# A change to a kernel

A Trainium2 kernel in Tile for eight cores. Each change is traced through the code before it is run; then its result is given, and at the end why.

## The inputs

From the reference program:

~~~python
D_MODEL = 1024
BATCH = 1
SEQ = 512
DEPTH = 2
N_MEM = 256
HEAD_DIM = 64
MIX_WIDTH = D_MODEL
MEM_HEADS = 4
MEM_WIDTH = MEM_HEADS * HEAD_DIM
MAIN_WIDTH = MIX_WIDTH - MEM_WIDTH
SB_HEADS = MAIN_WIDTH // HEAD_DIM
CONV_WIDTH = 3
D_FF = -(-8 * D_MODEL // (3 * 256)) * 256
N_A_LAYERS = DEPTH // 2
N_B_LAYERS = DEPTH - N_A_LAYERS
BLOCK_Q = 128
EPS = 1e-6
kernel_name = "shortconv_stickbreaking_yoco_hybrid"
_drawn_inputs = setup_float32
def setup_float32(seed: int = 0) -> dict:
    key = jax.random.key(0)
    ks = jax.random.split(key, 16)
    f32 = jnp.float32
    def nrm(k, shape, fan_in):
        return jax.random.normal(k, shape, f32) * (fan_in ** -0.5)
    def gain(k, shape):
        return jnp.ones(shape, f32) + 0.02 * jax.random.normal(k, shape, f32)
    x = jax.random.normal(ks[0], (BATCH, SEQ, D_MODEL), f32)
    mem = jax.random.normal(ks[1], (BATCH, N_MEM, D_MODEL), f32)
    return {
        "x": x,
        "mem": mem,
        "mix_norm": gain(ks[2], (DEPTH, D_MODEL)),
        "a_in": nrm(ks[3], (N_A_LAYERS, D_MODEL, 3 * MAIN_WIDTH + MEM_WIDTH), D_MODEL),
        "conv_w": nrm(ks[4], (N_A_LAYERS, CONV_WIDTH, MAIN_WIDTH), CONV_WIDTH),
        "b_in": nrm(ks[5], (N_B_LAYERS, D_MODEL, MAIN_WIDTH + MEM_WIDTH), D_MODEL),
        "kv_norm": gain(ks[6], (D_MODEL,)),
        "w_kv_shared": nrm(ks[7], (D_MODEL, 2 * MAIN_WIDTH), D_MODEL),
        "w_mem_kv": nrm(ks[8], (DEPTH, D_MODEL, 2 * MEM_WIDTH), D_MODEL),
        "w_o": nrm(ks[9], (DEPTH, MIX_WIDTH, D_MODEL), MIX_WIDTH),
        "ffn_norm": gain(ks[10], (DEPTH, D_MODEL)),
        "w_gate": nrm(ks[11], (DEPTH, D_MODEL, D_FF), D_MODEL),
        "w_up": nrm(ks[12], (DEPTH, D_MODEL, D_FF), D_MODEL),
        "w_down": nrm(ks[13], (DEPTH, D_FF, D_MODEL), D_FF),
        "mem_norm": gain(ks[14], (D_MODEL,)),
        "final_norm": gain(ks[15], (D_MODEL,)),
    }
def setup_float32(seed=0):
    import zlib
    import numpy as np
    out = dict(_drawn_inputs(seed))
    spreads = {}
    factors = {'kv_norm': 19.279, 'ffn_norm': 3.429, 'mem_norm': 8.0, 'final_norm': 8.218}
    for name, (base, spread) in spreads.items():
        noise = np.random.default_rng([zlib.crc32(name.encode()), seed]).standard_normal(out[name].shape)
        drawn = base * np.exp(spread * noise) if base else spread * noise
        out[name] = __import__('jax').numpy.asarray(drawn.astype(out[name].dtype))
    for name, factor in factors.items():
        out[name] = (out[name] * factor).astype(out[name].dtype)
    return out
def setup_inputs():
    return {k: jnp.asarray(v).astype(jnp.bfloat16) for k, v in setup_float32(0).items()}
~~~

## The kernel

This version passes the check below. Parts that the changes do not touch are left out, as marked.

~~~python
import numpy as np
import ml_dtypes
import concourse.bass as bass
from concourse import mybir
F32 = mybir.dt.float32
BF = mybir.dt.bfloat16
HF = mybir.dt.float16
ACT = mybir.ActivationFunctionType
ALU = mybir.AluOpType
AX = mybir.AxisListType
CORES = ("core_a", "core_b", "hbm")
EPS = 1e-6
FW = (128, 128, 96)
def input_shard_spec():
    return {
        "x": (None, None, CORES),
        "mem": (None, None, CORES),
        "mix_norm": (None, CORES),
        "kv_norm": (CORES,),
        "ffn_norm": (None, CORES),
        "mem_norm": (CORES,),
        "final_norm": (CORES,),
# ... lines 23 to 31 left out
        par = c % 2
# ... lines 33 to 41 left out
def kview(ap):
    return ap.rearrange("(k p) f -> p k f", p=128)
def kernel(tc, ins, outs):
    nc = tc.nc
    E = mybir.EngineType
    pid = nc.sync.partition_id()
    pidP = nc.tensor.partition_id()
    pidA = nc.scalar.partition_id()
    table = nc.inline_tensor(_consts(), name="ctable")
# ... lines 51 to 53 left out
def _body(tc, ins, out, sb, pp, table, pid, pidP, pidA):
    nc = tc.nc
    parP = pidP % 2
    PE, DVE, SCA, POOL, SP = nc.tensor, nc.vector, nc.scalar, nc.gpsimd, nc.sync
    mul, add, sub, mx_, mn_ = ALU.mult, ALU.add, ALU.subtract, ALU.max, ALU.min
    def S(shape, dt, name, bufs=1, tag=None):
        return sb.tile(shape, dt, name=name, tag=tag or name, bufs=bufs)
    def P(name, dt=F32, n=512):
        return pp.tile([128, n], dt, name=name, tag="mm", bufs=8)
    def H(h):
        return slice(h * 256, h * 256 + 256)
    def after(inst, dep):
        tc.add_manual_dep(inst.ins, dep.ins.name,
                          mybir.DependencyInfo(mybir.DependencyClass.Sync, mybir.DependencyReason.DATA),
                          reason="load order")
    zer = S([128, 512], BF, "zer")
    DVE.memset(zer[:], 0.0)
    def warm(n, name):
        ps = P("warm_" + name)
        for _ in range(n):
            PE.matmul(ps[:], lhsT=zer[:, 0:128], rhs=zer[:], start=True, stop=True)
# ... lines 75 to 80 left out
    Gb = S([128, 128], BF, "Gb")
# ... lines 82 to 85 left out
    SCA.dma_start(out=ident[:], in_=table[0, :, 0:128])
    SP.dma_start(out=xs[:], in_=ins["x"][0].rearrange("(j p) d -> p j d", p=128))
    SCA.dma_start(out=gr1[0:2, :], in_=ins["mix_norm"][:, :])
    SCA.dma_start(out=gr1[2:3, :], in_=ins["mem_norm"][:].unsqueeze(0))
    SCA.dma_start(out=gr2[3:6, 0:96], in_=ins["conv_w"][0, :, bass.ds(pidA * 96, 96)])
    SCA.dma_start(out=gr2[1:3, :], in_=ins["ffn_norm"][:, :])
    SCA.dma_start(out=gr2[0:1, :], in_=ins["kv_norm"][:].unsqueeze(0))
    parb = S([128, 2], BF, "parb")
    SCA.dma_start(out=parb[:], in_=table[bass.ds(pidA, 1), :, 576:578].rearrange("a p f -> (a p) f"))
# ... lines 95 to 100 left out
    def load_wa(i):
        return SP.dma_start(out=wa[i][:], in_=a_in[:, :, bass.ds(pid * 96 + 768 * i, 96)])
    def load_wmk(l):
        return SP.dma_start(out=wmk[:, :, l, :], in_=kview(ins["w_mem_kv"][l])[:, :, bass.ds(half_pid * 64, 64)])
    def load_wmv(l):
        return SP.dma_start(out=wmv[:, :, l, :], in_=kview(ins["w_mem_kv"][l])[:, :, bass.ds(half_pid * 64 + 256, 64)])
    load_wa(1)
    SP.dma_start(out=ms[:], in_=ins["mem"][0].rearrange("(j p) d -> p j d", p=128))
    SP.dma_start(out=wqm0[:], in_=a_in[:, :, bass.ds(half_pid * 64 + 2304, 64)])
# ... lines 110 to 112 left out
    wg, wu, wd = [], [], []
    def alloc_ffn(l):
        wg.append(S([128, 8, 352], BF, f"wg{l}", tag="wg"))
        wu.append(S([128, 8, 352], BF, f"wu{l}", tag="wu"))
        wd.append((S([128, 8, 2, 128], BF, f"wd{l}_a", tag="wda"), S([96, 8, 128], BF, f"wd{l}_b", tag="wdb")))
    def load_gu(l, kh):
        ks = slice(kh * 4, kh * 4 + 4)
        return (SP.dma_start(out=wg[l][:, ks], in_=kview(ins["w_gate"][l])[:, ks]),
                SP.dma_start(out=wu[l][:, ks], in_=kview(ins["w_up"][l])[:, ks]))
    def load_down(l):
        wdr = ins["w_down"][l].rearrange("(r f) d -> f r d", r=8)
        return [SP.dma_start(out=wd[l][0][:], in_=wdr[0:256].rearrange("(p j) r d -> p r j d", j=2)),
                SP.dma_start(out=wd[l][1][:], in_=wdr[256:352])]
    def ffcols(j):
        return slice(j, 256, 2) if j < 2 else slice(256, 352)
    b_in = kview(ins["b_in"][0])
    wkv = kview(ins["w_kv_shared"][:, :])
    wq = S([128, 8, 192], BF, "wq")
    wk = S([128, 8, 128], BF, "wk")
    wv = S([128, 8, 128], BF, "wv")
    hf = pid * 64 + half_pid * 64
    hs = half_pid * 192 + 128
    xg0t = S([128, 2, 8, 256], HF, "xg0")
    xg0 = [xg0t[:, h] for h in range(2)]
    gg = S([128, 8, 2], F32, "gg")
    mg = S([128, 8, 256], HF, "mg")
    ss0 = S([128, 8, 6], F32, "ss0")
    ym = [S([64, 8, 128], HF, f"ym{h}") for h in range(2)]
    yc = [S([96, 8, 256], HF, f"yc{h}") for h in range(2)]
    xf = [S([128, 8, 256], HF, f"xf{h}") for h in range(2)]
    ssf = [[S([128, 8, 2], F32, f"ssf{l}_{h}") for h in range(2)] for l in range(2)]
    hid = [[S([FW[j], 8, 256], HF, f"hid_{j}{h}") for h in range(2)] for j in range(3)]
    x2gt = S([128, 2, 8, 256], HF, "x2gt")
    x2g = [x2gt[:, h] for h in range(2)]
    ss2 = [S([128, 8, 2], F32, f"ss2{h}") for h in range(2)]
    yat = [S([128, 8, 256], HF, f"yat{h}") for h in range(2)]
    og = xg0
    sso = [S([128, 8, 2], F32, f"sso{h}") for h in range(2)]
    shared = [*xg0, gg, mg, ss0, *ym, *yc, *xf, *ssf[0], *ssf[1], *hid[0], *hid[1], *hid[2], *x2g, *ss2, *yat, *sso]
    def full(t):
        return t if isinstance(t, bass.AP) else t[:]
    hx = S([128, 8], F32, "nhalf")
    POOL.memset(hx[:], -0.5)
    qF = S([128, 512], HF, "qF")
    qS = S([128, 512], HF, "qS")
    POOL.memset(qF[64:128], 0.0)
    POOL.memset(qS[0:64], 0.0)
    with tc.collective(replica_groups=[list(range(8))], shared_outs=[full(t) for t in shared], sems=41) as cc:
        used = [0]
        def gather(dst, src):
            sem = cc.sems[used[0]]
            used[0] += 1
            dst = full(dst)
            n = cc.remote_dma_broadcast_einops(dst, src, remote_sem=sem, repeat="R p f -> S p R f")
            cc.wait_inc(sem, n, acquire=[dst])
        def sumsq(dst, src, tag):
            sq = S([128, 512], BF, "sq_" + tag, bufs=2, tag="sq")
            SCA.activation(sq[:, 0:256], src, ACT.Square)
            def rest():
                ps = P("ssp_" + tag)
                for j in range(2):
                    PE.matmul(ps[:, j:j + 1], lhsT=sq[:, j * 128:(j + 1) * 128], rhs=one, start=True, stop=True)
                sl_ = S([128, 2], F32, "ssl" + tag)
                p = DVE.tensor_copy(sl_[:], ps[:, 0:2])
                gather(dst, sl_[:])
                return p
            return rest
        def rstd(dst, gss, n, tag, inv=None):
            t = S([128, 8], F32, "rs_" + tag, bufs=2, tag="rs")
            DVE.reduce_sum(t[:, 0:n], gss.rearrange("p r n -> p n r"), axis=AX.X)
            t2 = S([128, 8], F32, "rs2_" + tag, bufs=2, tag="rs2")
            DVE.tensor_scalar(t2[:, 0:n], t[:, 0:n], 1.0 / 1024.0, EPS, op0=mul, op1=add)
            if inv is not None:
                DVE.reciprocal(inv, t2[:, 0:n])
            POOL.tensor_tensor(dst, t2[:, 0:n], hx[:, 0:n], op=ALU.pow)
        def bcast(dst, r, n, tag):
            ps = P("bc_" + tag)
            for j in range(n):
                PE.matmul(ps[:, j * 128:(j + 1) * 128], lhsT=r[:, j:j + 1].to_broadcast([128, 128]),
                          rhs=identf[:], start=True, stop=True)
            SCA.activation(dst, ps[:, 0:n * 128], ACT.Copy)
# ... lines 194 to 203 left out
        negT, neg1, maskF, maskS = cst[:, 0:128], cst[:, 128:256], cst[:, 256:384], cst[:, 384:448]
        one = onesb[:]
# ... lines 206 to 233 left out
        SP.dma_start(out=cst[:, 0:448], in_=tab[:, 128:576])
        SP.dma_start(out=wo_main0[:], in_=ins["w_o"][0, 0:768, :].rearrange("(r p) d -> p r d", p=96))
        SP.dma_start(out=wom[0][:], in_=ins["w_o"][0, 768:1024, :].rearrange("(h p) d -> p h d", p=64))
# ... lines 237 to 245 left out
        par = S([128, 2], F32, "par")
# ... lines 247 to 255 left out
        def second_gains():
            ps = P("gc2p", BF, 1024)
            PE.transpose(ps[:, 0:6], gr2[:], ident[0:6, 0:6])
            DVE.tensor_copy(gc2[:], ps[:, 0:6])
            ggl = S([128, 2], F32, "ggl")
            DVE.tensor_copy(ggl[:, 0:1], gc1[:, 1:2])
            DVE.tensor_copy(ggl[:, 1:2], gc2[:, 0:1])
            gather(gg, ggl[:])
        class MemAttn:
            def __init__(s, l):
                s.l, s.st = l, [{}, {}]
            def q(s, i, w, xt):
                ps = s.st[i]["qps"] = P(f"qm{s.l}{i}")
                for k in range(8):
                    PE.matmul(ps[0:64, 0:128], lhsT=w(k), rhs=xt[:, i, k, bass.ds(parP * 128, 128)], start=k == 0, stop=k == 7)
            def select(s, i, r):
                n = f"{s.l}{i}"
                q = s.st[i]["q"] = S([64, 128], HF, "qsel" + n, tag=f"qsel{i}")
                SCA.activation(q[:], s.st[i]["qps"][0:64, 0:128], ACT.Copy)
                t = S([128, 1], F32, "sct" + n)
                sc = s.st[i]["sc"] = S([128, 1], F32, "sc" + n)
                DVE.tensor_scalar(t[:], r[:, 2 * i:2 * i + 1], par8[:, 0:1], None, op0=mul)
                DVE.scalar_tensor_tensor(sc[:], r[:, 2 * i + 1:2 * i + 2], par8[:, 1:2], t[:], op0=mul, op1=add)
            def scores(s, i, kT):
                n = f"{s.l}{i}"
                sp = s.st[i]["s"] = P("msc" + n)
                PE.matmul(sp[:, 0:256], lhsT=s.st[i]["q"][:], rhs=kT[:], start=True, stop=True)
                mx = S([128, 1], F32, "mx" + n)
                DVE.reduce_max(mx[:], sp[:, 0:256], axis=AX.X)
                nb = s.st[i]["nb"] = S([128, 1], F32, "nb" + n)
                DVE.scalar_tensor_tensor(nb[:], mx[:], -1.0, s.st[i]["sc"][:], op0=mul, op1=mul)
            def exps(s, i):
                n = f"{s.l}{i}"
                pe = s.st[i]["pe"] = S([128, 256], F32, "pe" + n, tag=f"pe{i}")
                sm = s.st[i]["sm"] = S([128, 1], F32, "sm" + n)
                SCA.activation(pe[:], s.st[i]["s"][:, 0:256], ACT.Exp, bias=s.st[i]["nb"][:], scale=s.st[i]["sc"][:], accum_out=sm[:])
            def norm(s, i):
                n = f"{s.l}{i}"
                rc = S([128, 1], F32, "rc" + n)
                DVE.reciprocal(rc[:], s.st[i]["sm"][:])
                pn = s.st[i]["pn"] = S([128, 256], HF, "pn" + n, tag=f"pn{i}")
                DVE.tensor_scalar(pn[:], s.st[i]["pe"][:], rc[:], None, op0=mul)
            def transp(s, i, act=False):
                n = f"{s.l}{i}"
                pt = P("pt" + n, HF, 1024)
                for kt in range(2):
                    PE.transpose(pt[:, kt * 128:(kt + 1) * 128], s.st[i]["pn"][:, kt * 128:(kt + 1) * 128], identh[:])
                pT = s.st[i]["pT"] = S([128, 256], HF, "pT" + n, tag=f"pT{i}")
                if act:
                    SCA.activation(pT[:], pt[:, 0:256], ACT.Copy)
                else:
                    DVE.tensor_copy(pT[:], pt[:, 0:256])
            def out(s, i, v, act=False):
                n = f"{s.l}{i}"
                yo = P("yo" + n)
                for kt in range(2):
                    PE.matmul(yo[0:64, 0:128], lhsT=v[:, kt, s.l * 64:(s.l + 1) * 64], rhs=s.st[i]["pT"][:, kt * 128:(kt + 1) * 128],
                              start=kt == 0, stop=kt == 1)
                ys = S([64, 128], HF, "yms" + n, tag=f"yms{i}")
                p = SCA.activation(ys[:], yo[0:64, 0:128], ACT.Copy) if act else DVE.tensor_copy(ys[:], yo[0:64, 0:128])
                gather(ym[i], ys[:])
                return p
        def proj(w, M, rhs, ps, h):
            for k in range(8):
                PE.matmul(ps[0:M, 0:256], lhsT=w(k), rhs=rhs[h][:, k, :], start=k == 0, stop=k == 7)
        def mem_k(l):
            ps = P(f"mk{l}")
            for k in range(8):
                PE.matmul(ps[0:64, 0:256], lhsT=wmk[:, k, l, :], rhs=mg[:, k, :], start=k == 0, stop=k == 7)
            t = S([64, 256], HF, f"kTm{l}")
            DVE.tensor_tensor(t[:], ps[0:64, 0:256], rBm[0:64, :], op=mul)
            return t
        vm = S([128, 2, 128], HF, "vm")
        def mem_v(l):
            ps = P(f"mv{l}")
            for i in range(2):
                for k in range(8):
                    PE.matmul(ps[:, i * 64:(i + 1) * 64], lhsT=mg[:, k, i * 128:(i + 1) * 128], rhs=wmv[:, k, l, :],
                              start=k == 0, stop=k == 7)
            for i in range(2):
                SCA.activation(vm[:, i, l * 64:(l + 1) * 64], ps[:, i * 64:(i + 1) * 64], ACT.Copy, scale=r0[:, 4 + i:5 + i])
# ... lines 337 to 342 left out
            def __init__(s, h):
                s.h = h
            def c(s):
                s.cps = P(f"cps{s.h}")
                proj(lambda k: wa[1][:, k, :], 96, xg0, s.cps, s.h)
                s.c_ = S([96, 256], F32, f"c{s.h}", bufs=2, tag="c_")
                SCA.activation(s.c_[:], s.cps[0:96, 0:256], ACT.Copy)
            def u(s):
                ps = P(f"ups{s.h}")
                proj(lambda k: wa[2][:, k, :], 96, xg0, ps, s.h)
                s.cur = S([96, 256], F32, f"cur{s.h}", bufs=2, tag="cur")
                DVE.tensor_tensor(s.cur[:], ps[0:96, 0:256], s.c_[:], op=mul)
            def b(s):
                ps = P(f"bps{s.h}")
                proj(lambda k: wa[0][:, k, :], 96, xg0, ps, s.h)
                s.b_ = S([96, 256], F32, f"b{s.h}", bufs=2, tag="b_")
                SCA.activation(s.b_[:], ps[0:96, 0:256], ACT.Copy)
# ... lines 360 to 409 left out
        DVE.tensor_scalar(xTgf[:], xT[:], g_ffn[0], None, op0=mul)
        def send_x(dst, dst_ss, acc, res_g, res, gcol, h, l, x_new):
            pay = S([128, 256], HF, f"pay{l}{h}", bufs=2, tag="pay")
            p = DVE.scalar_tensor_tensor(pay[:], acc, gcol, res_g[:, H(h)], op0=mul, op1=add)
            gather(dst[h], pay[:])
            DVE.tensor_tensor(x_new[:, H(h)], acc, res[:, H(h)], op=add)
            return p, sumsq(dst_ss[h], x_new[:, H(h)], f"f{l}{h}")
        x1 = S([128, 512], F32, "x1", bufs=2, tag="xres")
        def wo0(h):
            acc = P(f"wo0{h}")
            for r in range(8):
                PE.matmul(acc[:, 0:256], lhsT=wo_main0[:, r, :], rhs=yc[h][:, r, :], start=r == 0, stop=False)
            for m in range(4):
                PE.matmul(acc[:, 0:256], lhsT=wom[0][:, m, :], rhs=ym[h][:, 2 * m:2 * m + 2, :], start=False, stop=m == 3)
            return send_x(xf, ssf[0], acc[:, 0:256], xTgf, xT, g_ffn[0], h, 0, x1)
        p, sum00 = wo0(0)
        c1.norms()
        c1.conv()
        m0.norm(1)
        kTm1 = mem_k(1)
        m0.transp(1)
        sum00()
        mem_v(1)
        p = m0.out(1, vm)
        a = SP.dma_start(out=wk[:, :, 0:64], in_=wkv[:, :, bass.ds(hf, 64)])
        after(a, p)
        SP.dma_start(out=wk[:, :, 64:128], in_=wkv[:, :, bass.ds(hs, 64)])
        load_down(0)
        SP.dma_start(out=Gb[:], in_=ins["final_norm"][:].unsqueeze(0).to_broadcast([128, 128]))
        SCA.preload_act_table_set("silu_and_others")
        def ffn(l, mid, hooks, between, finish):
            rB = S([128, 512], F32, f"rBf{l}", bufs=2, tag="rB")
            hl = [S([FW[j], 512], HF, f"hl{l}_{j}", tag=f"hl{j}") for j in range(3)]
            def evac(gu, j, h):
                M = FW[j]
                gs = S([128, 256], HF, f"gs{l}{j}{h}", bufs=2, tag="gs")
                DVE.tensor_tensor(gs[0:M], gu[0:M, 0:256], rB[0:M, H(h)], op=mul)
                sg = S([128, 256], HF, f"sg{l}{j}{h}", bufs=2, tag="sg")
                SCA.activation(sg[0:M], gs[0:M], ACT.Silu)
                us = S([128, 256], HF, f"us{l}{j}{h}", bufs=2, tag="us")
                DVE.tensor_tensor(us[0:M], gu[0:M, 256:512], rB[0:M, H(h)], op=mul)
                p = DVE.tensor_tensor(hl[j][:, H(h)], us[0:M], sg[0:M], op=mul)
                gather(hid[j][h], hl[j][:, H(h)])
                hooks(j, h, p)
            last_sum = None
            rrs = [S([128, 2], F32, f"rf{l}{h}") for h in range(2)]
            wait = None
            for n in range(6):
                h, j = n // 3, n % 3
                M = FW[j]
                gu = P(f"gu{l}{j}{h}")
                for w, o in ((wg[l], 0), (wu[l], 256)):
                    for k in range(8):
                        PE.matmul(gu[0:M, o:o + 256], lhsT=w[:, k, ffcols(j)], rhs=xf[h][:, k, :],
                                  start=k == 0, stop=k == 7)
                    if j == 1 and o == 0:
                        bcast(rB[:, H(h)], rrs[h], 2, f"f{l}{h}")
                        if h:
                            evac(*wait)
                if n == 0:
                    rstd(rrs[0][:], ssf[l][0][:], 2, f"f{l}0")
                    last_sum = mid()
                if n == 1:
                    last_sum()
                    evac(*wait)
                if j:
                    evac(gu, j, h)
                if n == 2:
                    rstd(rrs[1][:], ssf[l][1][:], 2, f"f{l}1")
                wait = (gu, j, h)
            for h in range(2):
                dp = P(f"dn{l}{h}")
                for j in range(3):
                    for r in range(8):
                        PE.matmul(dp[:, 0:256], lhsT=wd[l][0][:, r, j, :] if j < 2 else wd[l][1][:, r, :], rhs=hid[j][h][:, r, :],
                                  start=(j == 0 and r == 0), stop=(j == 2 and r == 7))
                    if h == 1 and j == 1:
                        between()
                finish(h, dp)
        wqh = S([128, 8, 192], HF, "wqh")
        wkh = S([128, 8, 128], HF, "wkh")
        wvh = S([128, 8, 128], HF, "wvh")
        def scale_w(eng, dst, src, c, gcol, f=None):
            for k in range(8):
                if f is None:
                    eng.tensor_scalar(dst[:, k, c], src[:, k, c], gg[:, k, gcol:gcol + 1], None, op0=mul)
                else:
                    eng.tensor_scalar(dst[:, k, c], src[:, k, c], gg[:, k, gcol:gcol + 1], f, op0=mul, op1=mul)
        def hooks0(j, h, p):
            if (j, h) == (0, 0):
                a = SP.dma_start(out=wv[:, :, 0:64], in_=wkv[:, :, bass.ds(hf + 768, 64)])
                after(a, p)
                SP.dma_start(out=wv[:, :, 64:128], in_=wkv[:, :, bass.ds(hs + 768, 64)])
            elif (j, h) == (2, 0):
                a = SP.dma_start(out=wq[:, :, 128:192], in_=b_in[:, :, bass.ds(half_pid * 64 + 768, 64)])
                after(a, p)
                scale_w(DVE, wqh, wq, slice(0, 128), 0, 0.125)
            elif (j, h) == (1, 0):
                scale_w(DVE, wkh, wk, slice(0, 128), 1)
            elif (j, h) == (0, 1):
                scale_w(DVE, wvh, wv, slice(0, 128), 1)
            elif (j, h) == (2, 1):
                scale_w(DVE, wqh, wq, slice(128, 192), 0)
        r2 = S([128, 4], F32, "r2")
        x2 = S([128, 512], F32, "x2", bufs=2, tag="xres")
        sums2 = []
        x2gf = S([128, 512], F32, "x2gf", tag="xgf2")
        def finish0(h, dp):
            pay = S([128, 256], HF, f"pay2{h}", bufs=2, tag="pay")
            p = DVE.tensor_tensor(pay[:], dp[:, 0:256], x1[:, H(h)], op=add)
            gather(x2g[h], pay[:])
            DVE.tensor_tensor(x2[:, H(h)], dp[:, 0:256], x1[:, H(h)], op=add)
            DVE.tensor_scalar(x2gf[:, H(h)], x2[:, H(h)], g_ffn[1], None, op0=mul)
            sums2.append(sumsq(ss2[h], x2[:, H(h)], f"2{h}"))
        def between0():
            sums2[0]()
        def mid0():
            p, f = wo0(1)
            a = SP.dma_start(out=wq[:, :, 0:64], in_=b_in[:, :, bass.ds(hf, 64)])
            after(a, p)
            SP.dma_start(out=wq[:, :, 64:128], in_=b_in[:, :, bass.ds(hs, 64)])
            return f
        ffn(0, mid0, hooks0, between0, finish0)
        SCA.preload_act_table_set("softplus")
        rB2 = S([128, 512], F32, "rB2", bufs=2, tag="rB")
        v1 = S([128, 4, 128], HF, "v1")
        kT1 = S([128, 512], HF, "kT1")
        m1 = MemAttn(1)
        qw1 = lambda k: wqh[:, k, 128:192]
        kq = [None, None]
        def qk_proj(h, mid=None):
            kq[h] = (P(f"kps{h}"), P(f"qps1{h}"))
            proj(lambda k: wkh[:, k, :], 128, x2g, kq[h][0], h)
            if mid:
                mid()
            proj(lambda k: wqh[:, k, 0:128], 128, x2g, kq[h][1], h)
        def qk_evac(h):
            kps, qps = kq[h]
            DVE.tensor_tensor(kT1[:, H(h)], kps[:, 0:256], rB2[:, H(h)], op=mul)
            DVE.tensor_tensor(qF[0:64, H(h)], qps[0:64, 0:256], rB2[0:64, H(h)], op=mul)
            DVE.tensor_tensor(qS[64:128, H(h)], qps[64:128, 0:256], rB2[64:128, H(h)], op=mul)
        def v_proj(h):
            ps = P(f"vps{h}")
            for i in range(2):
                for k in range(8):
                    PE.matmul(ps[:, i * 128:(i + 1) * 128], lhsT=x2g[h][:, k, i * 128:(i + 1) * 128], rhs=wvh[:, k, :],
                              start=k == 0, stop=k == 7)
            return ps
        def v_evac(h, ps):
            for i in range(2):
                SCA.activation(v1[:, 2 * h + i, :], ps[:, i * 128:(i + 1) * 128], ACT.Copy, scale=r2[:, 2 * h + i:2 * h + i + 1])
        class Chunk:
            def __init__(s, name, *parts):
                s.name, s.parts, o = name, [], 0
                for qb, w in parts:
                    s.parts.append((qb, w, o))
                    o += (qb + 1) * w
                s.n = o
            def z(s):
                s.zp = z = P("z" + s.name)
                for qb, w, o in s.parts:
                    if w == 128:
                        q, mask = qF[:, qb * 128:(qb + 1) * 128], maskF
                    else:
                        q, mask = qS[:].rearrange("p (i two) -> p two i", two=2)[:, bass.ds(parP, 1), qb * 64:(qb + 1) * 64], maskS
                        q = q.rearrange("p a f -> p (a f)")
                    for kt in range(qb + 1):
                        last = kt == qb
                        c = slice(o + kt * w, o + (kt + 1) * w)
                        PE.matmul(z[:, c], lhsT=kT1[:, kt * 128:(kt + 1) * 128], rhs=q, start=True, stop=not last)
                        if last:
                            PE.matmul(z[:, c], lhsT=ident[:], rhs=mask, start=False, stop=True)
            def soft(s):
                n = s.n
                s.L = S([128, 512], F32, "L" + s.name, bufs=3, tag="L")
                SCA.activation(s.L[:, 0:n], s.zp[:, 0:n], ACT.Softplus)
            def spls(s):
                n = s.n
                s.sp = S([128, 512], BF, "sp" + s.name, bufs=4, tag="sp")
                POOL.tensor_copy(s.sp[:, 0:n], s.L[:, 0:n])
                s.ls = S([128, 512], BF, "ls" + s.name, bufs=4, tag="ls")
                DVE.tensor_tensor(s.ls[:, 0:n], s.zp[:, 0:n], s.L[:, 0:n], op=sub)
            def tail(s):
                n = s.n
                s.tl = tl = P("tl" + s.name)
                PE.matmul(tl[:, 0:n], lhsT=ident[:], rhs=s.ls[:, 0:n], start=True, stop=False)
                for qb, w, o in s.parts:
                    for d in range(1, qb + 1):
                        m = (qb + 1 - d) * w
                        PE.matmul(tl[:, o:o + m], lhsT=neg1, rhs=s.sp[:, o + d * w:o + d * w + m], start=False, stop=False)
                PE.matmul(tl[:, 0:n], lhsT=negT, rhs=s.sp[:, 0:n], start=False, stop=True)
            def a(s):
                s.av = S([128, 512], HF, "a" + s.name, bufs=5, tag="av")
                SCA.activation(s.av[:, 0:s.n], s.tl[:, 0:s.n], ACT.Exp)
            def out(s, yps, i):
                qb, w, o = s.parts[i]
                if w == 128:
                    dst, v = yps[0:64, (qb % 2) * 128:(qb % 2) * 128 + 128], v1[:, :, 0:64]
                else:
                    dst, v = yps[:, 256 + (qb % 2) * 64:256 + (qb % 2) * 64 + 64], v1[:]
                for kt in range(qb + 1):
                    PE.matmul(dst, lhsT=v[:, kt, :], rhs=s.av[:, o + kt * w:o + (kt + 1) * w], start=kt == 0, stop=kt == qb)
        cA, cB, cC = Chunk("A", (3, 128)), Chunk("B", (3, 64), (2, 64)), Chunk("C", (2, 128))
        cD, cE = Chunk("D", (1, 128), (1, 64), (0, 64)), Chunk("E", (0, 128))
        def yout(h, yps):
            yl = S([128, 256], HF, f"yl{h}")
            DVE.tensor_copy(yl[0:64, :], yps[0:64, 0:256])
            ylv = yl[64:128, :].rearrange("p (i two) -> p two i", two=2)
            for t in range(2):
                DVE.tensor_scalar(ylv[:, t], yps[64:128, 256:384], par[64:128, t:t + 1], None, op0=mul)
            gather(yat[h], yl[:])
        x3 = S([128, 512], F32, "x3", bufs=2, tag="xres")
        def wo1_(h):
            acc = P(f"wo1{h}")
            for m in range(4):
                PE.matmul(acc[:, 0:256], lhsT=wom[1][:, m, :], rhs=ym[h][:, 2 * m:2 * m + 2, :], start=m == 0, stop=False)
            for r in range(8):
                PE.matmul(acc[:, 0:256], lhsT=wo1[:, r, :], rhs=yat[h][:, r, :], start=False, stop=r == 7)
            _, f = send_x(xf, ssf[1], acc[:, 0:256], x2gf, x2, g_ffn[1], h, 1, x3)
            return f
        rstd(r2[:, 0:2], ss2[0][:], 2, "20")
        late = []
        qk_proj(0, lambda: late.append(sums2[1]()))
        alloc_ffn(1)
        wo1v = ins["w_o"][1, 0:768, :].rearrange("(p t d) c -> d p t c", t=3, d=64)
        wo1d = wo1[:].rearrange("d (p t) c -> d p t c", t=2)
        a = SP.dma_start(out=wo1d[0:64, :, 0, :], in_=wo1v[:, :, 0, :])
        after(a, late[0])
        SP.dma_start(out=wo1d[0:64, :, 1, :], in_=wo1v[:, :, 1, :])
        for t in range(2):
            SP.dma_start(out=wo1d[64:128, :, t, :], in_=wo1v[:, :, 2, :])
        SP.dma_start(out=wom[1][:], in_=ins["w_o"][1, 768:1024, :].rearrange("(h p) d -> p h d", p=64))
        load_gu(1, 0)
        load_gu(1, 1)
        load_down(1)
        bcast(rB2[:, H(0)], r2[:, 0:2], 2, "20")
        qk_evac(0)
        m1.q(0, qw1, x2gt)
        m1.select(0, r2)
        rstd(r2[:, 2:4], ss2[1][:], 2, "21")
        kq[1] = (P("kps1"), P("qps11"))
        proj(lambda k: wkh[:, k, :], 128, x2g, kq[1][0], 1)
        cD.z()
        cE.z()
        cD.soft()
        cE.soft()
        cD.spls()
        cE.spls()
        SCA.preload_act_table_set("exp_and_others")
        proj(lambda k: wqh[:, k, 0:128], 128, x2g, kq[1][1], 1)
        bcast(rB2[:, H(1)], r2[:, 2:4], 2, "21")
        qk_evac(1)
        vp = v_proj(0)
        v_evac(0, vp)
        m1.scores(0, kTm1)
        cD.tail()
        cE.tail()
        cD.a()
        cE.a()
        m1.exps(0)
        cA.z()
        cB.z()
        cC.z()
        SCA.preload_act_table_set("softplus")
        cA.soft()
        cB.soft()
        cC.soft()
        yA = P("yA")
        cE.out(yA, 0)
        for i in range(3):
            cD.out(yA, i)
        yout(0, yA)
        vp = v_proj(1)
        v_evac(1, vp)
        m1.norm(0)
        m1.transp(0)
        cA.spls()
        m1.out(0, vm)
        cB.spls()
        cC.spls()
        SCA.preload_act_table_set("exp_and_others")
        m1.q(1, qw1, x2gt)
        m1.select(1, r2)
        cA.tail()
        cB.tail()
        m1.scores(1, kTm1)
        cC.tail()
        cA.a()
        cB.a()
        cC.a()
        m1.exps(1)
        SCA.preload_act_table_set("silu_and_others")
        sum10 = wo1_(0)
        yB = P("yB")
        cA.out(yB, 0)
        cB.out(yB, 0)
        cB.out(yB, 1)
        cC.out(yB, 0)
        yout(1, yB)
        sum10()
        m1.norm(1)
        m1.transp(1)
        m1.out(1, vm)
        ros = {}
        def final_r(h):
            ros[h] = S([128, 2], F32, f"ro{h}")
            rstd(ros[h][:], sso[h][:], 2, f"o{h}")
        def final_out(h, j):
            ob = S([128, 8, 128], BF, f"ob{h}{j}", bufs=4, tag="ob")
            DVE.tensor_scalar(ob[:], og[h][:, :, j * 128:(j + 1) * 128], ros[h][:, j:j + 1], None, op0=mul)
            t0 = (2 * h + j) * 128
            (SP if j == 0 else SCA).dma_start(out=out[0, t0:t0 + 128, :].rearrange("p (r d) -> p r d", r=8), in_=ob[:])
        def finish1(h, dp):
            if h == 1:
                final_r(0)
            x4 = S([128, 256], HF, f"x4{h}")
            DVE.tensor_tensor(x4[:], dp[:, 0:256], x3[:, H(h)], op=add)
            sl_ = S([128, 2], F32, f"sslo{h}")
            junk = S([128, 512], BF, f"sqo{h}", bufs=2, tag="sq")
            pay = S([128, 2, 128], HF, f"payo{h}", bufs=2, tag="pay")
            tps = []
            for j in range(2):
                tp = P(f"otp{h}{j}", HF, 1024)
                PE.transpose(tp[:, 0:128], x4[:, j * 128:(j + 1) * 128], identh[:])
                tps.append(tp)
            if h == 1:
                final_out(0, 0)
            SCA.activation(junk[:, 0:128], tps[0][:, 0:128], ACT.Square, accum_out=sl_[:, 0:1])
            DVE.tensor_tensor(pay[:, 1, :], tps[1][:, 0:128], Gb[:], op=mul)
            SCA.activation(junk[:, 128:256], tps[1][:, 0:128], ACT.Square, accum_out=sl_[:, 1:2])
            DVE.tensor_tensor(pay[:, 0, :], tps[0][:, 0:128], Gb[:], op=mul)
            gather(sso[h], sl_[:])
            gather(og[h], pay[:].rearrange("p j f -> p (j f)"))
            if h == 1:
                final_out(0, 1)
                final_r(1)
                for j in range(2):
                    final_out(1, j)
        ffn(1, lambda: wo1_(1), lambda j, h, p: None, lambda: None, finish1)
~~~

## The check

Each version is built for the chip and then run in the instruction-level simulator with its race detector on. The run must end, and the outputs must be finite and agree with the reference within bounds. A version can fail by a data race, a semaphore race, a deadlock, NaN or inf, wrong values, a read of memory that it has not written, or a refusal by the build. The simulator fills memory that was never written with NaN and refuses most reads of bytes that still belong to an earlier tile. Tile gives a tile its slot at its first write; tiles of one tag take their slots in the order in which the code first writes them, while other ready work may be reordered; a deadlock over slots is found when the kernel is built.

## Change 1, to the kernel above

~~~diff
--- before.py
+++ after.py
@@ -146,25 +146,31 @@
     x2g = [x2gt[:, h] for h in range(2)]
     ss2 = [S([128, 8, 2], F32, f"ss2{h}") for h in range(2)]
     yat = [S([128, 8, 256], HF, f"yat{h}") for h in range(2)]
-    og = xg0
-    sso = [S([128, 8, 2], F32, f"sso{h}") for h in range(2)]
-    shared = [*xg0, gg, mg, ss0, *ym, *yc, *xf, *ssf[0], *ssf[1], *hid[0], *hid[1], *hid[2], *x2g, *ss2, *yat, *sso]
+    og = [xg0[0], S([128, 8, 128], HF, "og1"), S([128, 8, 128], HF, "og2")]
+    sso = [S([128, 8, 2], F32, "sso0"), S([128, 8, 1], F32, "sso1"), S([128, 8, 1], F32, "sso2")]
+    shared = [*xg0, gg, mg, ss0, *ym, *yc, *xf, *ssf[0], *ssf[1], *hid[0], *hid[1], *hid[2], *x2g, *ss2, *yat, *sso, *og[1:]]
     def full(t):
         return t if isinstance(t, bass.AP) else t[:]
     hx = S([128, 8], F32, "nhalf")
     POOL.memset(hx[:], -0.5)
-    qF = S([128, 512], HF, "qF")
-    qS = S([128, 512], HF, "qS")
-    POOL.memset(qF[64:128], 0.0)
-    POOL.memset(qS[0:64], 0.0)
+    q1 = S([128, 512], HF, "q1")
     with tc.collective(replica_groups=[list(range(8))], shared_outs=[full(t) for t in shared], sems=41) as cc:
         used = [0]
-        def gather(dst, src):
-            sem = cc.sems[used[0]]
-            used[0] += 1
+        open_ = {}
+        def gather(dst, src, group=None, last=False):
+            if group in open_:
+                sem, n0, dsts = open_[group]
+            else:
+                sem, n0, dsts = cc.sems[used[0]], 0, []
+                used[0] += 1
             dst = full(dst)
-            n = cc.remote_dma_broadcast_einops(dst, src, remote_sem=sem, repeat="R p f -> S p R f")
-            cc.wait_inc(sem, n, acquire=[dst])
+            n0 += cc.remote_dma_broadcast_einops(dst, src, remote_sem=sem, repeat="R p f -> S p R f")
+            dsts = dsts + [dst]
+            if group is None or last:
+                cc.wait_inc(sem, n0, acquire=dsts)
+                open_.pop(group, None)
+            else:
+                open_[group] = (sem, n0, dsts)
         def sumsq(dst, src, tag):
             sq = S([128, 512], BF, "sq_" + tag, bufs=2, tag="sq")
             SCA.activation(sq[:, 0:256], src, ACT.Square)
@@ -268,10 +274,13 @@
                 ps = s.st[i]["qps"] = P(f"qm{s.l}{i}")
                 for k in range(8):
                     PE.matmul(ps[0:64, 0:128], lhsT=w(k), rhs=xt[:, i, k, bass.ds(parP * 128, 128)], start=k == 0, stop=k == 7)
-            def select(s, i, r):
+            def select(s, i, r, dve=False):
                 n = f"{s.l}{i}"
                 q = s.st[i]["q"] = S([64, 128], HF, "qsel" + n, tag=f"qsel{i}")
-                SCA.activation(q[:], s.st[i]["qps"][0:64, 0:128], ACT.Copy)
+                if dve:
+                    DVE.tensor_copy(q[:], s.st[i]["qps"][0:64, 0:128])
+                else:
+                    SCA.activation(q[:], s.st[i]["qps"][0:64, 0:128], ACT.Copy)
                 t = S([128, 1], F32, "sct" + n)
                 sc = s.st[i]["sc"] = S([128, 1], F32, "sc" + n)
                 DVE.tensor_scalar(t[:], r[:, 2 * i:2 * i + 1], par8[:, 0:1], None, op0=mul)
@@ -431,13 +440,13 @@
         sum00()
         mem_v(1)
         p = m0.out(1, vm)
-        a = SP.dma_start(out=wk[:, :, 0:64], in_=wkv[:, :, bass.ds(hf, 64)])
+        a = SP.dma_start(out=wk[:, :, 0:64], in_=wkv[:, :, bass.ds(hs, 64)])
         after(a, p)
-        SP.dma_start(out=wk[:, :, 64:128], in_=wkv[:, :, bass.ds(hs, 64)])
+        SP.dma_start(out=wk[:, :, 64:128], in_=wkv[:, :, bass.ds(hf, 64)])
         load_down(0)
         SP.dma_start(out=Gb[:], in_=ins["final_norm"][:].unsqueeze(0).to_broadcast([128, 128]))
         SCA.preload_act_table_set("silu_and_others")
-        def ffn(l, mid, hooks, between, finish):
+        def ffn(l, mid, hooks, between, finish, pieces):
             rB = S([128, 512], F32, f"rBf{l}", bufs=2, tag="rB")
             hl = [S([FW[j], 512], HF, f"hl{l}_{j}", tag=f"hl{j}") for j in range(3)]
             def evac(gu, j, h):
@@ -449,7 +458,12 @@
                 us = S([128, 256], HF, f"us{l}{j}{h}", bufs=2, tag="us")
                 DVE.tensor_tensor(us[0:M], gu[0:M, 256:512], rB[0:M, H(h)], op=mul)
                 p = DVE.tensor_tensor(hl[j][:, H(h)], us[0:M], sg[0:M], op=mul)
-                gather(hid[j][h], hl[j][:, H(h)])
+                if h == 0:
+                    gather(hid[j][h], hl[j][:, H(h)], f"hid{l}", j == 2)
+                else:
+                    gather(hid[j][h], hl[j][:, H(h)])
+                if j == 2 and h == 0:
+                    rstd(rrs[1][:], ssf[l][1][:], 2, f"f{l}1")
                 hooks(j, h, p)
             last_sum = None
             rrs = [S([128, 2], F32, f"rf{l}{h}") for h in range(2)]
@@ -474,18 +488,16 @@
                     evac(*wait)
                 if j:
                     evac(gu, j, h)
-                if n == 2:
-                    rstd(rrs[1][:], ssf[l][1][:], 2, f"f{l}1")
                 wait = (gu, j, h)
-            for h in range(2):
-                dp = P(f"dn{l}{h}")
+            for n, (h, c0_, c1_) in enumerate(pieces):
+                dp = P(f"dn{l}{n}")
                 for j in range(3):
                     for r in range(8):
-                        PE.matmul(dp[:, 0:256], lhsT=wd[l][0][:, r, j, :] if j < 2 else wd[l][1][:, r, :], rhs=hid[j][h][:, r, :],
-                                  start=(j == 0 and r == 0), stop=(j == 2 and r == 7))
-                    if h == 1 and j == 1:
-                        between()
-                finish(h, dp)
+                        PE.matmul(dp[:, 0:c1_ - c0_], lhsT=wd[l][0][:, r, j, :] if j < 2 else wd[l][1][:, r, :],
+                                  rhs=hid[j][h][:, r, c0_:c1_], start=(j == 0 and r == 0), stop=(j == 2 and r == 7))
+                        if n == 1 and j == 1 and r == 3:
+                            between()
+                finish(n, dp)
         wqh = S([128, 8, 192], HF, "wqh")
         wkh = S([128, 8, 128], HF, "wkh")
         wvh = S([128, 8, 128], HF, "wvh")
@@ -516,20 +528,23 @@
         x2gf = S([128, 512], F32, "x2gf", tag="xgf2")
         def finish0(h, dp):
             pay = S([128, 256], HF, f"pay2{h}", bufs=2, tag="pay")
-            p = DVE.tensor_tensor(pay[:], dp[:, 0:256], x1[:, H(h)], op=add)
+            DVE.tensor_tensor(pay[:], dp[:, 0:256], x1[:, H(h)], op=add)
             gather(x2g[h], pay[:])
             DVE.tensor_tensor(x2[:, H(h)], dp[:, 0:256], x1[:, H(h)], op=add)
+            if h == 0:
+                x2gf_(0)
+            sums2.append(sumsq(ss2[h], x2[:, H(h)], f"2{h}"))
+        def x2gf_(h):
             DVE.tensor_scalar(x2gf[:, H(h)], x2[:, H(h)], g_ffn[1], None, op0=mul)
-            sums2.append(sumsq(ss2[h], x2[:, H(h)], f"2{h}"))
         def between0():
             sums2[0]()
         def mid0():
             p, f = wo0(1)
-            a = SP.dma_start(out=wq[:, :, 0:64], in_=b_in[:, :, bass.ds(hf, 64)])
+            a = SP.dma_start(out=wq[:, :, 0:64], in_=b_in[:, :, bass.ds(hs, 64)])
             after(a, p)
-            SP.dma_start(out=wq[:, :, 64:128], in_=b_in[:, :, bass.ds(hs, 64)])
+            SP.dma_start(out=wq[:, :, 64:128], in_=b_in[:, :, bass.ds(hf, 64)])
             return f
-        ffn(0, mid0, hooks0, between0, finish0)
+        ffn(0, mid0, hooks0, between0, finish0, ((0, 0, 256), (1, 0, 256)))
         SCA.preload_act_table_set("softplus")
         rB2 = S([128, 512], F32, "rB2", bufs=2, tag="rB")
         v1 = S([128, 4, 128], HF, "v1")
@@ -537,17 +552,15 @@
         m1 = MemAttn(1)
         qw1 = lambda k: wqh[:, k, 128:192]
         kq = [None, None]
-        def qk_proj(h, mid=None):
+        def k_proj(h):
             kq[h] = (P(f"kps{h}"), P(f"qps1{h}"))
             proj(lambda k: wkh[:, k, :], 128, x2g, kq[h][0], h)
-            if mid:
-                mid()
+        def q_proj(h):
             proj(lambda k: wqh[:, k, 0:128], 128, x2g, kq[h][1], h)
-        def qk_evac(h):
-            kps, qps = kq[h]
-            DVE.tensor_tensor(kT1[:, H(h)], kps[:, 0:256], rB2[:, H(h)], op=mul)
-            DVE.tensor_tensor(qF[0:64, H(h)], qps[0:64, 0:256], rB2[0:64, H(h)], op=mul)
-            DVE.tensor_tensor(qS[64:128, H(h)], qps[64:128, 0:256], rB2[64:128, H(h)], op=mul)
+        def k_evac(h):
+            DVE.tensor_tensor(kT1[:, H(h)], kq[h][0][:, 0:256], rB2[:, H(h)], op=mul)
+        def q_evac(h):
+            DVE.tensor_tensor(q1[:, H(h)], kq[h][1][:, 0:256], rB2[:, H(h)], op=mul)
         def v_proj(h):
             ps = P(f"vps{h}")
             for i in range(2):
@@ -557,7 +570,7 @@
             return ps
         def v_evac(h, ps):
             for i in range(2):
-                SCA.activation(v1[:, 2 * h + i, :], ps[:, i * 128:(i + 1) * 128], ACT.Copy, scale=r2[:, 2 * h + i:2 * h + i + 1])
+                DVE.tensor_scalar(v1[:, 2 * h + i, :], ps[:, i * 128:(i + 1) * 128], r2[:, 2 * h + i:2 * h + i + 1], None, op0=mul)
         class Chunk:
             def __init__(s, name, *parts):
                 s.name, s.parts, o = name, [], 0
@@ -569,14 +582,16 @@
                 s.zp = z = P("z" + s.name)
                 for qb, w, o in s.parts:
                     if w == 128:
-                        q, mask = qF[:, qb * 128:(qb + 1) * 128], maskF
+                        rows, mask = slice(64, 128), maskF
+                        q = q1[rows, qb * 128:(qb + 1) * 128]
                     else:
-                        q, mask = qS[:].rearrange("p (i two) -> p two i", two=2)[:, bass.ds(parP, 1), qb * 64:(qb + 1) * 64], maskS
+                        rows, mask = slice(0, 64), maskS
+                        q = q1[rows].rearrange("p (i two) -> p two i", two=2)[:, bass.ds(parP, 1), qb * 64:(qb + 1) * 64]
                         q = q.rearrange("p a f -> p (a f)")
                     for kt in range(qb + 1):
                         last = kt == qb
                         c = slice(o + kt * w, o + (kt + 1) * w)
-                        PE.matmul(z[:, c], lhsT=kT1[:, kt * 128:(kt + 1) * 128], rhs=q, start=True, stop=not last)
+                        PE.matmul(z[:, c], lhsT=kT1[rows, kt * 128:(kt + 1) * 128], rhs=q, start=True, stop=not last)
                         if last:
                             PE.matmul(z[:, c], lhsT=ident[:], rhs=mask, start=False, stop=True)
             def soft(s):
@@ -616,8 +631,9 @@
             DVE.tensor_copy(yl[0:64, :], yps[0:64, 0:256])
             ylv = yl[64:128, :].rearrange("p (i two) -> p two i", two=2)
             for t in range(2):
-                DVE.tensor_scalar(ylv[:, t], yps[64:128, 256:384], par[64:128, t:t + 1], None, op0=mul)
+                p = DVE.tensor_scalar(ylv[:, t], yps[64:128, 256:384], par[64:128, t:t + 1], None, op0=mul)
             gather(yat[h], yl[:])
+            return p
         x3 = S([128, 512], F32, "x3", bufs=2, tag="xres")
         def wo1_(h):
             acc = P(f"wo1{h}")
@@ -628,68 +644,71 @@
             _, f = send_x(xf, ssf[1], acc[:, 0:256], x2gf, x2, g_ffn[1], h, 1, x3)
             return f
         rstd(r2[:, 0:2], ss2[0][:], 2, "20")
-        late = []
-        qk_proj(0, lambda: late.append(sums2[1]()))
+        k_proj(0)
+        late = sums2[1]()
+        q_proj(0)
         alloc_ffn(1)
         wo1v = ins["w_o"][1, 0:768, :].rearrange("(p t d) c -> d p t c", t=3, d=64)
         wo1d = wo1[:].rearrange("d (p t) c -> d p t c", t=2)
         a = SP.dma_start(out=wo1d[0:64, :, 0, :], in_=wo1v[:, :, 0, :])
-        after(a, late[0])
+        after(a, late)
         SP.dma_start(out=wo1d[0:64, :, 1, :], in_=wo1v[:, :, 1, :])
         for t in range(2):
             SP.dma_start(out=wo1d[64:128, :, t, :], in_=wo1v[:, :, 2, :])
         SP.dma_start(out=wom[1][:], in_=ins["w_o"][1, 768:1024, :].rearrange("(h p) d -> p h d", p=64))
         load_gu(1, 0)
-        load_gu(1, 1)
-        load_down(1)
+        rstd(r2[:, 2:4], ss2[1][:], 2, "21")
         bcast(rB2[:, H(0)], r2[:, 0:2], 2, "20")
-        qk_evac(0)
-        m1.q(0, qw1, x2gt)
-        m1.select(0, r2)
-        rstd(r2[:, 2:4], ss2[1][:], 2, "21")
-        kq[1] = (P("kps1"), P("qps11"))
-        proj(lambda k: wkh[:, k, :], 128, x2g, kq[1][0], 1)
+        k_evac(0)
+        q_evac(0)
+        k_proj(1)
+        bcast(rB2[:, H(1)], r2[:, 2:4], 2, "21")
+        k_evac(1)
         cD.z()
         cE.z()
         cD.soft()
         cE.soft()
+        m1.q(0, qw1, x2gt)
+        m1.select(0, r2)
+        SCA.preload_act_table_set("exp_and_others")
         cD.spls()
         cE.spls()
-        SCA.preload_act_table_set("exp_and_others")
-        proj(lambda k: wqh[:, k, 0:128], 128, x2g, kq[1][1], 1)
-        bcast(rB2[:, H(1)], r2[:, 2:4], 2, "21")
-        qk_evac(1)
-        vp = v_proj(0)
-        v_evac(0, vp)
-        m1.scores(0, kTm1)
+        q_proj(1)
+        q_evac(1)
         cD.tail()
         cE.tail()
+        m1.scores(0, kTm1)
         cD.a()
         cE.a()
         m1.exps(0)
+        SCA.preload_act_table_set("softplus")
+        vp = v_proj(0)
+        v_evac(0, vp)
         cA.z()
         cB.z()
         cC.z()
-        SCA.preload_act_table_set("softplus")
         cA.soft()
         cB.soft()
         cC.soft()
+        SCA.preload_act_table_set("exp_and_others")
         yA = P("yA")
         cE.out(yA, 0)
         for i in range(3):
             cD.out(yA, i)
-        yout(0, yA)
+        m1.norm(0)
+        p = yout(0, yA)
+        m1.transp(0)
         vp = v_proj(1)
-        v_evac(1, vp)
-        m1.norm(0)
-        m1.transp(0)
         cA.spls()
         m1.out(0, vm)
+        after(load_gu(1, 1)[0], p)
+        load_down(1)
         cB.spls()
         cC.spls()
-        SCA.preload_act_table_set("exp_and_others")
         m1.q(1, qw1, x2gt)
-        m1.select(1, r2)
+        m1.select(1, r2, dve=True)
+        v_evac(1, vp)
+        x2gf_(1)
         cA.tail()
         cB.tail()
         m1.scores(1, kTm1)
@@ -698,6 +717,7 @@
         cB.a()
         cC.a()
         m1.exps(1)
+        m1.norm(1)
         SCA.preload_act_table_set("silu_and_others")
         sum10 = wo1_(0)
         yB = P("yB")
@@ -706,43 +726,55 @@
         cB.out(yB, 1)
         cC.out(yB, 0)
         yout(1, yB)
+        m1.transp(1)
         sum10()
-        m1.norm(1)
-        m1.transp(1)
         m1.out(1, vm)
+        warm(3, "f1")
+        epsb = S([128, 1], F32, "epsb")
+        POOL.memset(epsb[:], EPS)
         ros = {}
-        def final_r(h):
-            ros[h] = S([128, 2], F32, f"ro{h}")
-            rstd(ros[h][:], sso[h][:], 2, f"o{h}")
-        def final_out(h, j):
-            ob = S([128, 8, 128], BF, f"ob{h}{j}", bufs=4, tag="ob")
-            DVE.tensor_scalar(ob[:], og[h][:, :, j * 128:(j + 1) * 128], ros[h][:, j:j + 1], None, op0=mul)
-            t0 = (2 * h + j) * 128
-            (SP if j == 0 else SCA).dma_start(out=out[0, t0:t0 + 128, :].rearrange("p (r d) -> p r d", r=8), in_=ob[:])
-        def finish1(h, dp):
-            if h == 1:
-                final_r(0)
-            x4 = S([128, 256], HF, f"x4{h}")
-            DVE.tensor_tensor(x4[:], dp[:, 0:256], x3[:, H(h)], op=add)
-            sl_ = S([128, 2], F32, f"sslo{h}")
-            junk = S([128, 512], BF, f"sqo{h}", bufs=2, tag="sq")
-            pay = S([128, 2, 128], HF, f"payo{h}", bufs=2, tag="pay")
+        def final_r(n, w):
+            t = S([128, 2], F32, f"rso{n}")
+            DVE.reduce_sum(t[:, 0:w], sso[n][:, :, 0:w].rearrange("p r n -> p n r"), axis=AX.X)
+            sd = S([128, 2], F32, f"sdo{n}")
+            SCA.activation(sd[:, 0:w], t[:, 0:w], ACT.Sqrt, bias=epsb[:], scale=1.0 / 1024.0)
+            ros[n] = S([128, 2], F32, f"ro{n}")
+            DVE.reciprocal(ros[n][:, 0:w], sd[:, 0:w])
+        def final_out(n, j):
+            ob = S([128, 8, 128], BF, f"ob{n}{j}", bufs=4, tag="ob")
+            DVE.tensor_scalar(ob[:], og[n][:, :, j * 128:(j + 1) * 128], ros[n][:, j:j + 1], None, op0=mul)
+            t0 = (n + j + (n > 0)) * 128
+            SP.dma_start(out=out[0, t0:t0 + 128, :].rearrange("p (r d) -> p r d", r=8), in_=ob[:])
+        PIECES = ((0, 0, 256), (1, 0, 128), (1, 128, 256))
+        def finish1(n, dp):
+            if n == 0:
+                SCA.preload_act_table_set("sqrt_and_others")
+            if n == 1:
+                final_r(0, 2)
+            h, c0_, c1_ = PIECES[n]
+            w = (c1_ - c0_) // 128
+            x4 = S([128, 256], HF, f"x4{n}")
+            DVE.tensor_tensor(x4[:, 0:w * 128], dp[:, 0:w * 128], x3[:, h * 256 + c0_:h * 256 + c1_], op=add)
+            sl_ = S([128, 2], F32, f"sslo{n}")
+            junk = S([128, 512], BF, f"sqo{n}", bufs=2, tag="sq")
+            pay = S([128, 2, 128], HF, f"payo{n}", bufs=2, tag="pay")
             tps = []
-            for j in range(2):
-                tp = P(f"otp{h}{j}", HF, 1024)
+            for j in range(w):
+                tp = P(f"otp{n}{j}", HF, 1024)
                 PE.transpose(tp[:, 0:128], x4[:, j * 128:(j + 1) * 128], identh[:])
                 tps.append(tp)
-            if h == 1:
+            for j in range(w):
+                SCA.activation(junk[:, j * 128:(j + 1) * 128], tps[j][:, 0:128], ACT.Square, accum_out=sl_[:, j:j + 1])
+            for j in reversed(range(w)):
+                DVE.tensor_tensor(pay[:, j, :], tps[j][:, 0:128], Gb[:], op=mul)
+            gather(sso[n], sl_[:, 0:w])
+            gather(og[n], pay[:, 0:w].rearrange("p j f -> p (j f)"))
+            if n == 1:
                 final_out(0, 0)
-            SCA.activation(junk[:, 0:128], tps[0][:, 0:128], ACT.Square, accum_out=sl_[:, 0:1])
-            DVE.tensor_tensor(pay[:, 1, :], tps[1][:, 0:128], Gb[:], op=mul)
-            SCA.activation(junk[:, 128:256], tps[1][:, 0:128], ACT.Square, accum_out=sl_[:, 1:2])
-            DVE.tensor_tensor(pay[:, 0, :], tps[0][:, 0:128], Gb[:], op=mul)
-            gather(sso[h], sl_[:])
-            gather(og[h], pay[:].rearrange("p j f -> p (j f)"))
-            if h == 1:
                 final_out(0, 1)
-                final_r(1)
-                for j in range(2):
-                    final_out(1, j)
-        ffn(1, lambda: wo1_(1), lambda j, h, p: None, lambda: None, finish1)
+            if n == 2:
+                final_r(1, 1)
+                final_out(1, 0)
+                final_r(2, 1)
+                final_out(2, 0)
+        ffn(1, lambda: wo1_(1), lambda j, h, p: None, lambda: None, finish1, PIECES)
~~~

### Trace

1. Diff, in order.
 - `og`, `sso`, `shared`: two new receive tiles [128,8,128] fp16 and three `sso` tiles.
 - `qF`, `qS` and their memsets become `q1`.
 - `gather` gains `group`/`last` and `open_`.
 - `select` gains a DVE path.
 - `wk`, `wq`: the `hs` and `hf` columns swap places.
 - `ffn`: grouped sends for `hid[j][0]`, `rstd(rrs[1])` moved into `evac`, down projection over `pieces`, `between` moved.
 - `finish0`: `x2gf_` split off.
 - Projections split; `v_evac` moved to DVE; `z` uses 64-row operands.
 - Attention order, preloads and `load_gu(1, 1)` moved.
 - Tail: `warm(3, "f1")`, `epsb`, Sqrt-based `final_r`, three pieces.

2. Semaphores against `sems=41`. Printed gathers before: gg 1, ym 4, send_x 4, sumsq 6, hid 12, x2g 2, yat 2, final 4, so 35. The shared tiles xg0 (two), mg, ss0 and yc (two) account for 6 more, giving 41. After: three `hid` sends with h=0 share one semaphore per layer, saving 4, and a third final piece adds 2. That is 39, within 41.

3. Can the grouped wait be met early? Trips of the gate loop: n=0 sets `wait`; n=1 runs `evac(*wait)` for (0,0), then `evac(gu, 1, 0)`; n=2 runs (2,0). First trip stores (sem, n0, [hid00]); second adds; third adds and, with `j == 2`, runs `cc.wait_inc(sem, n0, acquire=dsts)` over all three. No other wait exists on that semaphore, and the total requires every increment, so a mixture of partial sends cannot satisfy it. Ungrouped gathers between use `None`, which is never stored in `open_`. Layer 1 uses the key `hid1` and a new semaphore. The first reader of `hid[j][0]` is the down projection, after the wait.

4. Moved `rstd(rrs[1][:], ssf[l][1][:], ...)`: `ssf[l][1]` is gathered by `last_sum()` at n=1; the call is in evac(2,0) at n=2; the reader is the bcast at n=4. `rrs` is bound before any `evac` runs. Closed by `if n == 1: last_sum()`.

5. Head swap. `wk` 0:64 is now `hs` and 64:128 `hf`; `wq` likewise, and `scale_w` covers 0:128 with one gain column each. So rows 64:128 of `kT1` and `q1` hold the full-width head, rows 0:64 the shared one. `z` takes `slice(64, 128)` with `maskF` for w=128 and `slice(0, 64)` with `maskS` otherwise. `wv` did not swap, and `out` still uses `v1[:, :, 0:64]` for w=128 and rows 64:128 of the result otherwise. Values agree. The zero halves were only needed for the 128-row contraction, which is gone.

6. Does `z` create a row-tile PSUM conflict? The Trainium skill's PSUM page says writes from different row tiles into one bank and quadrant at once collide. Chunk D puts both kinds in `zD`: rows 64:128 for kt=0 and kt=1, then `PE.matmul(z[:, c], lhsT=ident[:], rhs=mask, ...)` with K=128, then rows 0:64 for (1,64), again the identity, then (0,64) and the identity. Each switch between row halves has the full-height identity matmul between, which occupies both halves. The TensorE page states that matmuls start and end in program order. Chunks A and C use only rows 64:128, B only rows 0:64, E only rows 64:128. The Tile notes keep queue order for two TensorE accesses of one bank. The two row tiles therefore do not overlap here. Start partitions 0 and 64 match in both operands, so the tile position is legal. Each `start=True` group whose sum continues is followed at once by its identity matmul, so a later clear of the bits hits only finished columns.

7. PSUM slots, tag `mm`, 8. k_proj(0), q_proj(0) plus ssp: 3. zD, zE plus qm: 3; `spls` frees the z tiles. tlD, tlE, msc0: 3. zA, zB, zC, yA: 4, then vps1 in place of yA, plus a short pt or yo: at most 5. tlA, tlB, msc1, tlC: 4, since `v_evac(1, vp)` precedes the tails. Final piece: dn and up to two otp. `qps11` is declared in k_proj(1) but takes a slot only at q_proj(1). No cycle.

8. SBUF tags. `L` bufs=3: D and E are freed by spls, then A, B, C take three. `sp`, `ls` bufs=4: C needs D's release, which comes at `cD.tail()` earlier. `av` has 5 for 5. `ob` has 4 for 4. `pay` bufs=2: payo2 waits for payo0's send, which has no later dependency. Growth is 4 KiB for og1/og2, about 1 KiB of small tiles and x4, less 1 KiB for the q tiles.

9. Moved reads. bcast of `r2[:, 2:4]` follows its rstd, and `ss2[1]` was gathered by `late = sums2[1]()`. `kT1` H(1) is written before cA.z, as is `q1` H(1) by `q_evac(1)`. D and E use only H(0). `v1[:, 0:2]` is written before yA, and `v1[:, 2:4]` before yB. `x2gf_(1)` precedes `wo1_(1)`, its only reader for that half; `x2gf_(0)` runs in `finish0(0)`, before `wo1_(0)`. `m1.norm(1)` follows exps(1).

10. Could `after(load_gu(1, 1)[0], p)` hang? `p` is the last yout(0) write, depending on yA, av and v1, none of which needs `wg[1]`, `wd[1]` or a later load. `load_gu(1, 0)` and the wo1 loads precede. The consumers sit in ffn(1). No cycle.

11. Activation tables. Softplus for D, E sits before the exp preload, Exp before the next softplus preload, A/B/C Softplus before the second exp preload, and Exp for A/B/C before silu. All Silu calls precede the pieces loop, hence the sqrt preload in finish1(0). Square and Copy remain; the ScalarE page lists cheap functions as filler in every set, naming copy but not square for sqrt. The kernel already runs Square under several sets.

12. Final pieces. `final_r`: reduce of [128,8,w] over r, Sqrt(t/1024 + eps) with `epsb` written by POOL.memset, reciprocal: the same rstd, finite. Indices: t0 = 0, 128 for n=0, 256 for n=1, 384 for n=2. Residual slices are 0:256, 256:384, 384:512. `og[0]` is `xg0[0]`, whose conv-layer reads are many gathers earlier; `og[1:]` and all `sso` tiles are listed in `shared`. `sso[1]` receives `sl_[:, 0:1]`, written by `accum_out`. Every core sends piece 0 before waiting on it in `final_r(0, 2)`, so no cross-core cycle.

13. Operand legality. `v_evac` reads one PSUM tensor and an SBUF scalar; the DVE `select` copies PSUM to SBUF. `warm` writes a tile nobody reads, from `zer`, which was memset.

14. Weighing: no definite fault was met. The riskiest new access is the pair of row halves sharing `zD`, closed by the full-height identity matmul between them; the grouped semaphore comes next, closed by its single wait on the total. The forecast is a pass, with residual doubt over those two.

Verdict before the run: it passes the check (chance of passing: 77 in 100).

### Result

The version failed with a data race.

~~~text
concourse.bass_interp.WorkerRaceCondition: Worker process crashed during simulation: 3 (exit code 1), 4 (exit code 1), 7 (exit code 1), 8 (exit code 1)
Worker 3 raised bass_rust.PsumBankConflict: PSUM bank conflict (core 2): PE WRITE(zD_966) and the earlier PE WRITE(zD_966) both use PSUM bank 6, partitions 0-31, and nothing orders them: the earlier instruction is PE instruction #738 and engine PE is only synchronized with PE instructions through #716. PSUM collision: two Tensor Engine matmuls from different row tiles (stationary operands at SBUF partitions 64 and 0, tiling mode 64x128) write the same PSUM bank quadrant (partitions 0-127 and 0-127) without ordering. The PE array runs different row tiles of one tiling mode concurrently; on trn2 [cut]
Prior Instruction I-968 :  PE Matmult out=[dt.float32@zD_966_set+128:[[512, 128], [1, 128]]] in=[dt.float16@q1_177_set+32896:[[512, 64], [1, 128]], dt.float16@kT1_897_set+32896:[[512, 64], [1, 128]]] start_tensor_calc=True stop_tensor_calc=False tile_size=(64, 128) tile_position=(64, 0) ldweights=False  layer=timed_kernel
Current Instruction I-970 :  PE Matmult out=[dt.float32@zD_966_set+256:[[512, 128], [1, 64]]] in=[dt.float16@q1_177_set:R[PE_tmp_2881][[512, 64], [2, 64]], dt.float16@kT1_897_set:[[512, 64], [1, 128]]] start_tensor_calc=True stop_tensor_calc=True tile_size=(64, 128) tile_position=(0, 0) ldweights=False  layer=timed_kernel
Prior Instruction Traceback:
File "kernel.py", line 53, in kernel
_body(tc, ins, outs[0], sb, pp, table, pid, pidP, pidA)
File "kernel.py", line 667, in _body
cD.z()
File "kernel.py", line 594, in z
PE.matmul(z[:, c], lhsT=kT1[rows, kt * 128:(kt + 1) * 128], rhs=q, start=True, stop=not last)
~~~

## Trying a fix

The message, cut after "on trn2", names two PE writes of `zD` in bank 6. I-968 is the kt=1 product of part (1, 128), at columns 128:256, from stationary rows 64. I-970 opens part (1, 64) at column 256, from rows 0. The identity matmul between them gives queue order only: PE is synchronized through #716, the earlier write is #738. Step 6 took that matmul for a barrier. The change set this off with `kT1[rows, ...]` and the two `rows` slices, since `Chunk("D", (1, 128), (1, 64), (0, 64))` mixes widths. A repair can keep the row tiles out of one bank. Regrouping D and E by width does so without extra slots or waits and keeps the 64-row operands. A, B and C each use one width.

~~~diff
--- before.py
+++ after.py
@@ -626,5 +626,5 @@
                     PE.matmul(dst, lhsT=v[:, kt, :], rhs=s.av[:, o + kt * w:o + (kt + 1) * w], start=kt == 0, stop=kt == qb)
         cA, cB, cC = Chunk("A", (3, 128)), Chunk("B", (3, 64), (2, 64)), Chunk("C", (2, 128))
-        cD, cE = Chunk("D", (1, 128), (1, 64), (0, 64)), Chunk("E", (0, 128))
+        cD, cE = Chunk("D", (1, 128), (0, 128)), Chunk("E", (1, 64), (0, 64))
         def yout(h, yps):
             yl = S([128, 256], HF, f"yl{h}")
@@ -693,7 +693,8 @@
         SCA.preload_act_table_set("exp_and_others")
         yA = P("yA")
-        cE.out(yA, 0)
-        for i in range(3):
+        for i in range(2):
             cD.out(yA, i)
+        for i in range(2):
+            cE.out(yA, i)
         m1.norm(0)
         p = yout(0, yA)
~~~

D then writes `zD` only from rows 64:128 and E writes `zE` only from rows 0:64, besides full-height identity matmuls, and two live tiles never share a bank. D takes 384 columns and E 192, both within 512; the chunk count and every slot count stay. All four results still reach `yA` in the same columns. The remaining risk is a fault this early stop hid, in the grouped sends, the Sqrt tail or the three pieces; a pass is more likely. Chance of passing: 82 in 100.

The patched version passed the check.

The pass confirms the cause: with D and E regrouped by width, no z tile takes 64-row matmuls from both row halves, and the report is gone. The patch cures the fault and adds no wait. Keeping the row tiles out of one bank was not the only possible repair, since the rule also allows synchronization between them. It keeps the 64-row operands and the number of chunks, and gives up only the old grouping and order of the writes to `yA`. The out-order hunk was not run alone, and the patched version was not run on a chip. A, B and C need no mending.

## Why change 1 failed

The deciding rule stands in the message and in the Trainium skill's PSUM page: different row tiles of one tiling mode must not write one bank and quadrant without synchronization. Within one tile, Tile leaves two TensorE accesses of one bank to queue order, which is not enough across row tiles.

Before the change, `z` used all 128 rows of `kT1` with `qF` or `qS`, whose unused halves were memset to zero, so the products in D came from no separate row tiles.

For a chip, the page gives error 1004 or silently wrong sums for such writes, but not for a case with a full-height matmul between them, so harm here is unclear.

The trace in hindsight. Step 6 found the right place and closed it wrongly. It wrote "Each switch between row halves has the full-height identity matmul between", which is true, then assumed that this orders the 64-row writes on either side. Nothing that it cites supports that. The Trainium skill's page on TensorE gives program order for starts and ends, yet also shows row tiles overlapping, starting about 4 ns apart, so program order does not mean that writes are disjoint in time.

The step also wrote "The Tile notes keep queue order for two TensorE accesses of one bank" and dropped the exception in that same rule: queue order is enough except across row tiles, and each row tile should have its own PSUM tile. The step had itself read that "Chunk D puts both kinds in `zD`"; with the exception kept, one tile taking both halves with no semaphore between them would have decided the case.

Step 14 repeated the closure while ranking this access riskiest. The grouped semaphore, its other doubt, is in the patched version unchanged, and that version passed. The count of 39 semaphores in step 2 holds, though six of them are inferred from shared tiles whose sends are not printed.

To carry over. When a change cuts a matmul's contraction to part of the rows, check that no quadrant of a PSUM bank receives matmuls from two row tiles of one tiling mode without a wait or an explicit drain between them; a full-height matmul queued between them should not be counted as ordering.
